# A change to a kernel

A Trainium2 kernel in raw Bass. Each change is traced through the code before it is run; then its result is given, and at the end why.

## The inputs

From the reference program:

~~~python
D_MODEL = 1024
BATCH = 1
SEQ = 512
DEPTH = 2
DEC_BATCH = 1
DEC_SEQ = 256
PAST_LEN = 128
GRID_W = 64
NORM_EPS = 1e-6
GLA_HEADS = 4
GLA_DK = 64
GLA_DV = 128
GLA_RANK = 16
GLA_GATE_NORM = 16.0
GLA_CHUNK = 64
FNET_GROUPS = 4
FNET_GW = 128
ATTN_HEADS = 8
KV_HEADS = 2
HEAD_DIM = 128
ROPE_THETA = 10000.0
Q_BLOCK = 128
FFN_HIDDEN = -(-8 * D_MODEL // (3 * 256)) * 256
AB_IN = 2 * GLA_HEADS * GLA_DK + 2 * GLA_HEADS * GLA_DV + 2 * GLA_RANK + FNET_GROUPS * FNET_GW
AB_OUT = GLA_HEADS * GLA_DV + FNET_GROUPS * FNET_GW
C_IN = (ATTN_HEADS + 2 * KV_HEADS) * HEAD_DIM
kernel_name = 'hybrid_gla_fnet_axial_gqa_encoder'
_drawn_inputs = setup_inputs
def setup_inputs(seed: int = 0) -> dict:
    key = jax.random.key(seed)
    ks = jax.random.split(key, 24)
    ne = (DEPTH + 1) // 2
    no = DEPTH // 2
    f32 = jnp.float32
    def nrm(k, shape, scale):
        return jax.random.normal(k, shape, f32) * scale
    def gain(k, shape):
        return 1.0 + 0.01 * jax.random.normal(k, shape, f32)
    return {
        'x_prompt': nrm(ks[0], (BATCH, SEQ, D_MODEL), 1.0),
        'x_sample': nrm(ks[1], (DEC_BATCH, DEC_SEQ, D_MODEL), 1.0),
        'ab_norm': gain(ks[2], (ne, D_MODEL)),
        'ab_w_in': nrm(ks[3], (ne, D_MODEL, AB_IN), D_MODEL ** -0.5),
        'gla_up_f': nrm(ks[4], (ne, GLA_RANK, GLA_HEADS * GLA_DK), GLA_RANK ** -0.5),
        'gla_bias_f': nrm(ks[5], (ne, GLA_HEADS * GLA_DK), 0.1),
        'gla_up_b': nrm(ks[6], (ne, GLA_RANK, GLA_HEADS * GLA_DK), GLA_RANK ** -0.5),
        'gla_bias_b': nrm(ks[7], (ne, GLA_HEADS * GLA_DK), 0.1),
        'gla_out_norm': gain(ks[8], (ne, GLA_DV)),
        'ab_w_out': nrm(ks[9], (ne, AB_OUT, D_MODEL), AB_OUT ** -0.5),
        'c_norm': gain(ks[10], (no, D_MODEL)),
        'c_w_in': nrm(ks[11], (no, D_MODEL, C_IN), D_MODEL ** -0.5),
        'c_q_norm': gain(ks[12], (no, HEAD_DIM)),
        'c_k_norm': gain(ks[13], (no, HEAD_DIM)),
        'c_w_out': nrm(ks[14], (no, ATTN_HEADS * HEAD_DIM, D_MODEL), (ATTN_HEADS * HEAD_DIM) ** -0.5),
        'ffn_norm': gain(ks[15], (DEPTH, D_MODEL)),
        'ffn_w_gate': nrm(ks[16], (DEPTH, D_MODEL, FFN_HIDDEN), D_MODEL ** -0.5),
        'ffn_w_up': nrm(ks[17], (DEPTH, D_MODEL, FFN_HIDDEN), D_MODEL ** -0.5),
        'ffn_w_down': nrm(ks[18], (DEPTH, FFN_HIDDEN, D_MODEL), FFN_HIDDEN ** -0.5),
    }
def setup_inputs(seed=0):
    import zlib
    import numpy as np
    out = dict(_drawn_inputs(seed))
    spreads = {}
    factors = {'ab_norm': 5.455,
     'gla_bias_f': 4.393,
     'gla_bias_b': 4.549,
     'gla_out_norm': 8.0,
     'c_norm': 8.0,
     'c_q_norm': 23.482,
     'c_k_norm': 8.0,
     'ffn_norm': 5.987}
    for name, (base, spread) in spreads.items():
        noise = np.random.default_rng([zlib.crc32(name.encode()), seed]).standard_normal(out[name].shape)
        drawn = base * np.exp(spread * noise) if base else spread * noise
        out[name] = __import__('jax').numpy.asarray(drawn.astype(out[name].dtype))
    for name, factor in factors.items():
        out[name] = (out[name] * factor).astype(out[name].dtype)
    return out
~~~

## The kernel

This version passes the check below. Parts that the changes do not touch are left out, as marked.

~~~python
from contextlib import ExitStack
import numpy as np
import concourse.bass as bass
import concourse.mybir as mybir
from concourse.alu_op_type import AluOpType as ALU
ACT = mybir.ActivationFunctionType
F32 = mybir.dt.float32
F32R = mybir.dt.float32r
AX = mybir.AxisListType
P = 128
D = 1024
KT = D // P
SEQ, DEC = 512, 256
TOK = SEQ + DEC
TT = TOK // P
HALF = TOK // 2
HT = TT // 2
EPS = 1e-6
HEADS, DK, DV, RANK, CHUNK = 4, 64, 128, 16, 64
NCH = TOK // CHUNK
GATE_NORM = 16.0
FG, FW = 4, 128
AH, KVH, HD = 8, 2, 128
FFN = 2816
FT = FFN // P
CHUNKS = (8, 8, 6)
assert sum(CHUNKS) == FT
ROPE_THETA, GRID_W = 10000.0, 64
SLOT = KT * P
C_Q, C_K, C_V = 0, HEADS * DK, 2 * HEADS * DK
C_R = C_V + HEADS * DV
C_L = C_R + HEADS * DV
C_F = C_L + 2 * RANK
AB_UNITS = ([("l", 0, C_L)] + [("q", j, C_Q + P * j) for j in range(2)] + [("k", j, C_K + P * j) for j in range(2)]
            + [("v", j, C_V + P * j) for j in range(4)] + [("r", j, C_R + P * j) for j in range(4)]
            + [("f", j, C_F + P * j) for j in range(4)])
C_UNITS = ([("k", j, (AH + j) * HD) for j in range(KVH)] + [("v", j, (AH + KVH + j) * HD) for j in range(KVH)]
           + [("q", j, j * HD) for j in range(AH)])
QK = [(n, kind, j) for n, (kind, j, _) in enumerate(C_UNITS) if kind != "v"]
SEGMENTS = [("load", KT), ("ab", len(AB_UNITS)), ("fnet", 6), ("ab_out", KT)]
for _l in range(2):
    if _l:
        SEGMENTS += [("c", len(C_UNITS)), ("c_out", KT)]
    for _c, _t in enumerate(CHUNKS):
        SEGMENTS += [(f"gate_up{_l}{_c}", 2 * _t), (f"down{_l}{_c}", KT)]
SEGMENTS += [("store", KT)]
BASE, _n = {}, 0
for _name, _k in SEGMENTS:
    BASE[_name] = _n
    _n += _k
N_WEIGHTS = BASE["store"] - KT
FNET_END = BASE["ab_out"]
CHAIN = {"ab": 0, "o": 1, "ffn0": 1 + HEADS, "c": 2 + HEADS, "qk": 3 + HEADS, "ffn1": 3 + HEADS + len(QK)}
COL = {"ab": 0, "ffn0": KT, "c": 2 * KT, "ffn1": 3 * KT, "out": 4 * KT, "qn": 4 * KT + 1, "kn": 4 * KT + 2,
       "bias": 4 * KT + 3, "eps": 4 * KT + 7}
N_COL = 4 * KT + 8
SEQS = ((0, SEQ // CHUNK), (SEQ // CHUNK, NCH))
STATES = ([(c, c + 1, c == a) for a, b in SEQS for c in range(a, b - 1)],
          [(c, c - 1, c == b - 1) for a, b in SEQS for c in range(b - 1, a, -1)])
NS = len(STATES[0])
FIRSTS = ({a for a, _ in SEQS}, {b - 1 for _, b in SEQS})
STEPS, ITEMS, LAST_STEP = [], [], []
# ... lines 63 to 68 left out
HEAD_STEPS = len(STEPS) // AH
PLAN = {}
def _put(slot, *event):
    PLAN.setdefault(slot, []).append(event)
UNIT_OF = [n for n, _, _ in QK]
LAG = 3
for _i, (_n, _kind, _j) in enumerate(QK):
    _at = 8 * (_n + 1)
    if _kind == "q":
        for _r in range(HEAD_STEPS):
            _t = _j * HEAD_STEPS + _r
            _put(_at + 11 + _r + LAG, "flip", _t)
            if _t in LAST_STEP:
                _put(_at + 12 + _r + LAG, "values", LAST_STEP.index(_t))
                _put(_at + 13 + _r + LAG, "result", LAST_STEP.index(_t))
for _i, (_n, _kind, _j) in enumerate(QK):
    _at = 8 * (_n + 1)
    if _kind == "q":
        for _r in range(HEAD_STEPS):
            _put(_at + 11 + _r, "scores", _j * HEAD_STEPS + _r)
            _put(_at + 12 + _r, "softmax", _j * HEAD_STEPS + _r)
    _put(_at + 2, "sums", _i)
    _put(_at + (4 if _kind == "q" else 5), "turn", _i, 0)
    _put(_at + (6 if _kind == "q" else 5), "turn", _i, 1)
    _put(_at + 8, "split", _i)
SLOTS = max(PLAN) + 1
def broadcasts(g):
    return g + 1 if g < CHAIN["qk"] + KVH else CHAIN["qk"] + KVH + (g == CHAIN["ffn1"])
def reads(n):
    return n + 1 - max(0, min(n + 1, FNET_END) - BASE["fnet"])
def trunk_kernel(nc, x_prompt, x_sample, ab_w_in, ab_w_out, c_w_in, c_w_out, w_gate, w_up, w_down,
                 columns, up_pad, tables, rope, dft, y_prompt, y_sample):
    ctx = ExitStack()
    with ctx:
        place = [-(-nc.sbuf_base // 32) * 32]
        def at(name, shape, offset, dt=F32):
            return nc.alloc_sbuf_tensor_at(name, [P, *shape], dt, offset=offset)
        def fresh(nbytes):
            place[0] += -(-nbytes // 32) * 32
            return place[0] - -(-nbytes // 32) * 32
        KB3 = TOK * 4
        x = at("x", [KT, TOK], fresh(KT * KB3))
        A = fresh(2 * KT * KB3)
        B = fresh(2 * KT * KB3)
        Dreg = fresh(32768)
        Treg = fresh(6 * KB3)
# ... lines 115 to 132 left out
        pairA = at("pair_a", [KT, 2, TOK], A, F32R)
        pairB = at("pair_b", [KT, 2, TOK], B, F32R)
        T = [at(f"t{j}", [TOK], Treg + j * KB3) for j in range(6)]
# ... lines 136 to 148 left out
        kintok = at("kintok", [2, TT, 2, P], A + 6 * KB3)
        state = at("state", [NCH, 2, P], A + 10 * KB3)
        fpair = at("fpair", [2, 2, TOK], Dreg + 4 * KB3, F32R)
        wave = at("wave", [2, FG, TT, 2 * FW], A, F32R)
        kpair = at("kpair", [KVH, 2, TOK], Dreg, F32R)
        v_c = at("v_c", [TT, KVH * HD], Dreg + 4 * KB3)
        ropes = at("ropes", [2, TOK], Dreg + 6 * KB3)
        probs = [T[5], sumsq, upw]
        probs = [probs[0][:, 0:SEQ], probs[1][:, 0:SEQ], probs[2][:, :, :].rearrange("p a b -> p (a b)")]
        probsT = at("probs_t", [4, SEQ], Dreg + 8 * KB3)
        unit_ps = ctx.enter_context(nc.psum_tensor("unit_ps", [P, 2, 2, 512], F32))
        misc_ps = ctx.enter_context(nc.psum_tensor("misc_ps", [P, 4, 512], F32))
        def ups(n):
            return unit_ps[:, n % 2, :, 0:HALF]
        def two(ap):
            return ap.rearrange("p (a b) -> p a b", a=2)
        def sem(name):
            return ctx.enter_context(nc.semaphore(name))
        x_landed = [sem(f"x_landed{j}") for j in range(2)]
# ... lines 168 to 199 left out
        pT_done, pT_read, pv_done, pv_hi, pv_lo = (sem("pT_done"), sem("pT_read"), sem("pv_done"), sem("pv_hi"),
                                                   sem("pv_lo"))
        y_stored = sem("y_stored")
        def flip_bank(j):
            return misc_ps[:, 2, :] if j % 2 == 0 else unit_ps[:, 1, 0, :]
        values_bank = unit_ps[:, 1, 1, :]
        def wave_product(eng, i):
            if i < FG * HT - 1:
                eng.wait_ge(wave_done, i + 1)
            else:
                eng.wait_ge(unit_done, BASE["fnet"] + 1)
        def token_product(eng, part, g):
            if g < FG - 1:
                eng.wait_ge(y_done, (FG - 1) * part + g + 1)
            else:
                eng.wait_ge(unit_done, BASE["fnet"] + 5 + part)
        block = ctx.enter_context(nc.Block())
        @block.sync
        def _(sp):
            sp.dma_start(x_tok[:, 0:SEQ // P, :], x_prompt.rearrange("(m p) d -> p m d", p=P)).then_inc(x_landed[0], 16)
            sp.dma_start(x_tok[:, SEQ // P:, :], x_sample.rearrange("(m p) d -> p m d", p=P)).then_inc(x_landed[1], 16)
            def weights(w, src, kt, slot=None):
                s = w % 2 if slot is None else slot
                if slot is not None or w >= 2:
                    sp.wait_ge(lo_split, w - 1)
                sp.dma_start(raw[:, s, 0:kt, :], src.rearrange("(k p) n -> p k n", p=P)).then_inc(weights_landed[s], 16)
            def columns_of(w0, mat, count, kt):
                with sp.Fori(0, count // 2) as i:
                    for s in range(2):
                        weights(w0 + s + 2 * i, mat[:, bass.ds((2 * i + s) * P, P)], kt, slot=(w0 + s) % 2)
            for n, (_, _, c) in enumerate(AB_UNITS):
                weights(n, ab_w_in[:, c:c + P], KT)
            for j in range(6):
                w = BASE["fnet"] - KT + j
                sp.wait_ge(lo_split, w - 1)
                sp.dma_start(raw[:, w % 2, :, :], dft[j].rearrange("p (k n) -> p k n", k=KT)).then_inc(
                    weights_landed[w % 2], 16)
            columns_of(BASE["ab_out"] - KT, ab_w_out, KT, KT)
            for layer in range(2):
                if layer:
                    for n, (_, _, c) in enumerate(C_UNITS):
                        weights(BASE["c"] - KT + n, c_w_in[:, c:c + P], KT)
                    columns_of(BASE["c_out"] - KT, c_w_out, KT, KT)
                first = 0
                for c, tiles in enumerate(CHUNKS):
                    w0 = BASE[f"gate_up{layer}{c}"] - KT
                    with sp.Fori(0, tiles) as i:
                        for s, mat in enumerate((w_gate, w_up)):
                            weights(w0 + s + 2 * i, mat[layer][:, bass.ds((first + i) * P, P)], KT, slot=(w0 + s) % 2)
                    columns_of(BASE[f"down{layer}{c}"] - KT, w_down[layer][first * P:(first + tiles) * P, :], KT, tiles)
                    first += tiles
            for n in range(KT):
                sp.wait_ge(unit_read, reads(BASE["store"] + n))
                sl = slice(n * P, (n + 1) * P)
                sp.dma_start(y_prompt[:, sl].rearrange("(m p) d -> p m d", p=P),
                             y_tok[:, 0:SEQ // P, sl]).then_inc(y_stored, 16)
                sp.dma_start(y_sample[:, sl].rearrange("(m p) d -> p m d", p=P),
                             y_tok[:, SEQ // P:, sl]).then_inc(y_stored, 16)
            sp.wait_ge(y_stored, 32 * KT)
        @block.tensor
        def _(pe):
            def product3(out, w_hi, w_lo, m_hi, m_lo, start, stop):
                pe.matmul(out, w_hi, m_hi, start=start, stop=False)
                pe.matmul(out, w_hi, m_lo, start=False, stop=False)
                return pe.matmul(out, w_lo, m_hi, start=False, stop=stop)
            def linear(n, slot, pair, kt, waits, middle=None):
                pe.wait_ge(lo_split, n - KT + 1)
                pe.wait_ge(unit_read, waits[2])
                pe.wait_ge(waits[0], waits[1] - 1)
                for k in range(kt):
                    if k == kt - 1:
                        pe.wait_ge(waits[0], waits[1])
                    for h in range(2):
                        last = product3(unit_ps[:, slot, h, 0:HALF], whi[:, slot, k, :], wlo[:, slot, k, :],
                                        pair[:, k, 0, h * HALF:(h + 1) * HALF], pair[:, k, 1, h * HALF:(h + 1) * HALF],
                                        k == 0, k == kt - 1)
                last.then_inc(unit_done, 1)
            def linear_tokens(n, pair, waits):
                slot = n % 2
                pe.wait_ge(lo_split, n - KT + 1)
                pe.wait_ge(unit_read, waits[2])
                pe.wait_ge(waits[0], waits[1])
                for m in range(TT):
                    out = unit_ps[:, slot, m // HT, (m % HT) * P:(m % HT + 1) * P]
                    for k in range(KT):
                        last = product3(out, pair[:, k, 0, m * P:(m + 1) * P], pair[:, k, 1, m * P:(m + 1) * P],
                                        whi[:, slot, k, :], wlo[:, slot, k, :], k == 0, k == KT - 1)
                last.then_inc(unit_done, 1)
            def column_sums(g, squares):
                for m in range(TT):
                    last = pe.matmul(misc_ps[:, 0, 2 * m:2 * m + 2], squares[:, m * P:(m + 1) * P], ones[:, :],
                                     start=True, stop=True)
                last.then_inc(colsum_done, 1)
            def broadcast(g):
                pe.wait_ge(inv_done, g + 1)
                if g:
                    pe.wait_ge(bc_read, broadcasts(g) - 1)
                for m in range(TT):
                    last = pe.matmul(misc_ps[:, 1 + m // HT, (m % HT) * P:(m % HT + 1) * P],
                                     inv[:, g % 2, m:m + 1].to_broadcast([P, P]), ident, start=True, stop=True)
                last.then_inc(bc_done, 1)
            def trunk_norm(g, r):
                pe.wait_ge(sq_summed, KT * (r + 1))
                column_sums(g, sumsq)
                broadcast(g)
# ... lines 305 to 308 left out
            for n in range(KT):
                if n >= 2:
                    pe.wait_ge(unit_read, reads(n - 2))
                for m in range(TT):
                    last = pe.transpose(unit_ps[:, n % 2, m // HT, (m % HT) * P:(m % HT + 1) * P],
                                        x_tok[:, m, n * P:(n + 1) * P], ident)
                last.then_inc(unit_done, 1)
            for j, (kind, _, _) in enumerate(AB_UNITS):
                n = BASE["ab"] + j
                waits = (h_lo, KT, reads(n - 2))
                if kind == "v":
                    linear_tokens(n, pairA, waits)
                else:
                    linear(n, n % 2, pairA, KT, waits)
                if j == 0:
                    trunk_norm(CHAIN["ab"], 0)
# ... lines 325 to 360 left out
                def scores(m):
                    if d or m:
                        pe.wait_ge(att_masked, TT * d + m)
                    for h in range(HEADS):
                        last = pe.matmul(misc_ps[:, 2, h * P:(h + 1) * P], kin[:, h // 2, m * P:(m + 1) * P],
                                         qpad[:, h, m * P:(m + 1) * P], start=True, stop=True)
                    last.then_inc(att_done, 1)
# ... lines 368 to 434 left out
            last.then_inc(unit_done, 1)
            def out_projection(seg, pair, ready, count, kt):
                n0 = BASE[seg]
                with pe.Fori(0, KT // 2) as i:
                    for s in range(2):
                        linear(n0 + s + 2 * i, (n0 + s) % 2, pair, kt, (ready, count, reads(n0 + s - 2) + 2 * i))
            def ffn(layer, g, r, pair, acts):
                done = FT * layer
                for c, tiles in enumerate(CHUNKS):
                    n0 = BASE[f"gate_up{layer}{c}"]
                    def gate_up(i, between=None):
                        for s in range(2):
                            linear(n0 + s + 2 * i, (n0 + s) % 2, pair, KT,
                                   (h_lo, KT * (r + 1), reads(n0 + s - 2) + 2 * i))
                            if s == 0 and between:
                                between()
                    gate_up(0, (lambda: trunk_norm(g, r)) if c == 0 else None)
                    with pe.Fori(1, tiles) as i:
                        gate_up(i)
                    done += tiles
                    out_projection(f"down{layer}{c}", acts, act_lo, done, tiles)
            out_projection("ab_out", pairB, mixed_lo, HEADS + 2 * FG, KT)
            ffn(0, CHAIN["ffn0"], 1, pairA, pairB)
            def head_sums(i):
                pe.wait_ge(qk_sq, i + 1)
                bank = 3 if QK[i][1] == "q" else 0
                if i:
                    pe.wait_ge(rot_read, 2 * i)
                for m in range(TT):
                    last = pe.matmul(misc_ps[:, bank, 2 * m:2 * m + 2], T[1][:, m * P:(m + 1) * P], ones[:, :],
                                     start=True, stop=True)
                last.then_inc(colsum_done, 1)
            def turn(i, half):
                pe.wait_ge(qk_gain, i + 1)
                pe.wait_ge(root_done, CHAIN["qk"] + i + 1)
                if QK[i][1] == "q" and half:
                    pe.wait_ge(rot_read, 2 * i + 1)
                bank = 0 if QK[i][1] == "k" and half else 3
                pe.matmul(misc_ps[:, bank, 0:HALF], rot, T[2 + i % 2][:, half * HALF:(half + 1) * HALF],
                          start=True, stop=True).then_inc(rot_done, 1)
            def attention_scores(j):
                _, h, s0, ln, qt = STEPS[j]
                pe.wait_ge(qk_lo, KVH + h + 1)
                if j >= 2:
                    pe.wait_ge(s_exp, j - 1)
                q = slice(s0 + qt * P, s0 + (qt + 1) * P)
                kv = h // (AH // KVH)
                last = product3(misc_ps[:, j % 2, 0:ln], pairB[:, h, 0, q], pairB[:, h, 1, q],
                                kpair[:, kv, 0, s0:s0 + ln], kpair[:, kv, 1, s0:s0 + ln], True, True)
                last.then_inc(s_done, 1)
            def flip(j):
                ln = STEPS[j][3]
                pe.wait_ge(s_norm, j + 1)
                if j >= 2:
                    pe.wait_ge(pT_read, j - 1)
                for m in range(ln // P):
                    last = pe.transpose(flip_bank(j)[:, m * P:(m + 1) * P], probs[j % 3][:, m * P:(m + 1) * P], ident)
                last.then_inc(pT_done, 1)
            def values(a):
                h, s0, ln = ITEMS[a]
                kv = h // (AH // KVH)
                pe.wait_ge(pT_read, LAST_STEP[a] + 1)
                if a:
                    pe.wait_ge(pv_lo, a)
                for m in range(ln // P):
                    last = pe.matmul(values_bank[:, 0:ln], v_c[:, s0 // P + m, kv * HD:(kv + 1) * HD],
                                     probsT[:, m, 0:ln], start=m == 0, stop=m == ln // P - 1)
                last.then_inc(pv_done, 1)
            def between(slot):
                for what, i, *half in PLAN.get(slot, ()):
                    if what == "sums":
                        head_sums(i)
                    elif what == "turn":
                        if QK[i][1] == "k" and not half[0]:
                            broadcast(CHAIN["qk"] + i)
                        turn(i, *half)
                    elif what == "scores":
                        attention_scores(i)
                    elif what == "flip":
                        flip(i)
                    elif what == "values":
                        values(i)
            pe.wait_ge(unit_read, reads(BASE["c"] - 1))
            for j, (kind, _, _) in enumerate(C_UNITS):
                n = BASE["c"] + j
                pe.wait_ge(lo_split, n - KT + 1)
                for slot in range(8):
# ... lines 522 to 524 left out
                    if j and slot == 4:
                        pe.wait_ge(unit_read, reads(n - 1))
                    if kind == "v":
                        for q in range(6 * slot, 6 * slot + 6):
                            m, k = q // KT, q % KT
                            last = product3(unit_ps[:, 0, half, (m % HT) * P:(m % HT + 1) * P],
                                            pairA[:, k, 0, m * P:(m + 1) * P], pairA[:, k, 1, m * P:(m + 1) * P],
                                            whi[:, n % 2, k, :], wlo[:, n % 2, k, :], k == 0, k == KT - 1)
                    else:
                        for k in (2 * (slot % 4), 2 * (slot % 4) + 1):
                            if j == 0:
                                pe.wait_ge(h_lo, 2 * KT + k + 1)
                            tokens = slice(half * HALF, (half + 1) * HALF)
                            last = product3(unit_ps[:, 0, half, 0:HALF], whi[:, n % 2, k, :], wlo[:, n % 2, k, :],
                                            pairA[:, k, 0, tokens], pairA[:, k, 1, tokens], k == 0, k == KT - 1)
                    if slot % 4 == 3:
                        last.then_inc(unit_done if half else half_done, 1)
                    if j == 0 and slot == 4:
                        trunk_norm(CHAIN["c"], 2)
                    between(8 * j + slot)
            for slot in range(8 * len(C_UNITS), SLOTS):
                between(slot)
            pe.wait_ge(pv_lo, len(ITEMS))
            out_projection("c_out", pairB, pv_lo, len(ITEMS), KT)
            ffn(1, CHAIN["ffn1"], 3, pairA, pairB)
            for f in range(KT):
                n = BASE["store"] + f
                pe.wait_ge(unit_read, max(reads(n - 2), reads(BASE["store"] - KT + f)))
                for m in range(TT):
                    last = pe.transpose(unit_ps[:, n % 2, m // HT, (m % HT) * P:(m % HT + 1) * P],
                                        x[:, f, m * P:(m + 1) * P], ident)
                last.then_inc(unit_done, 1)
        @block.scalar
        def _(act):
# ... lines 559 to 561 left out
            def split_hi(w, slot=None, turn=None):
                s = w % 2 if slot is None else slot
                act.wait_ge(weights_landed[s], 16 * ((w // 2 if turn is None else turn) + 1))
                if slot is not None or w >= 2:
                    act.wait_ge(unit_done, w - 2 + KT + 1)
                act.activation(whi[:, s, :, :], raw[:, s, :, :], ACT.Copy).then_inc(hi_split, 1)
            def ahead(n):
                if n - KT + 2 < N_WEIGHTS:
                    split_hi(n - KT + 2)
            def ahead_loop(n0, s, i):
                w = n0 - KT + 2 + s
                split_hi(w + 2 * i, slot=w % 2, turn=w // 2 + i)
            def finish(f, n_read, r, gain, pair, tile):
                if not isinstance(f, int) or f:
                    act.wait_ge(sq_summed, f)
                act.wait_ge(unit_read, n_read)
                act.activation(pair[:, tile, 0, :], x[:, tile, :], ACT.Copy,
                               scale=cols[:, bass.ds(COL[gain] + tile, 1)] if not isinstance(tile, int)
                               else cols[:, COL[gain] + tile:COL[gain] + tile + 1]).then_inc(h_hi, 1)
                act.activation(T[2][:, :], x[:, tile, :], ACT.Square).then_inc(sq_ready, 1)
            def root_of(g, width):
                act.wait_ge(colsum_done, g + 1)
                act.activation(root[:, g % 2, :], misc_ps[:, 0, 0:2 * TT:2], ACT.Sqrt, scale=1.0 / width,
                               bias=cols[:, COL["eps"]:COL["eps"] + 1]).then_inc(root_done, 1)
# ... lines 586 to 591 left out
            for j, (kind, k, _) in enumerate(AB_UNITS):
# ... lines 593 to 605 left out
                if kind == "r":
                    act.wait_ge(unit_read, reads(n))
                    act.activation(r_ab[:, k, :], r_ab[:, k, :], ACT.Silu).then_inc(r_silu, 1)
            act.wait_ge(pad_zeroed, 4)
# ... lines 610 to 629 left out
            def head_squares(h):
                act.wait_ge(o_read, 2 * TT)
                if h >= 2:
                    act.wait_ge(colsum_done, CHAIN["o"] + h - 1)
                act.activation(T[2 + h % 2][:, :], o_ab[:, h, :], ACT.Square).then_inc(osq_ready, 1)
                root_of(CHAIN["o"] + h, DV)
            head_squares(0)
            for h in range(HEADS):
                if h + 1 < HEADS:
                    head_squares(h + 1)
                act.wait_ge(o_gated, h + 1)
                act.activation(pairB[:, h, 0, :], T[4][:, :], ACT.Copy).then_inc(mixed_hi, 1)
            def group_hi(g):
                if g >= 2:
                    act.wait_ge(wave_done, HT * (g - 1))
                act.activation(fpair[:, g % 2, 0, :], f_ab[:, g, :], ACT.Copy).then_inc(f_hi, 1)
# ... lines 646 to 656 left out
            for part, (s0, ln) in enumerate(((0, SEQ), (SEQ, DEC))):
                if part:
                    ahead(BASE["fnet"] + 5)
                for g in range(FG):
                    token_product(act, part, g)
                    act.activation(pairB[:, HEADS + g, 0, s0:s0 + ln], misc_ps[:, g, 0:ln], ACT.Copy).then_inc(mixed_hi, 1)
            def out_projection(seg, r=None, gain=None, pair=None):
                n0 = BASE[seg]
                if seg == "down12":
                    for s in range(KT - 2):
                        ahead(n0 + s)
                    return
                with act.Fori(0, KT // 2) as i:
                    for s in range(2):
                        ahead_loop(n0, s, i)
                        if r is not None:
                            finish(KT * r + s + 2 * i, reads(n0 + s) + 2 * i, r, gain, pair, s + 2 * i)
            def ffn(layer, g, acts, nxt):
                root_of(g, D)
                done = FT * layer
                for c, tiles in enumerate(CHUNKS):
                    n0 = BASE[f"gate_up{layer}{c}"]
                    with act.Fori(0, tiles) as i:
                        ahead_loop(n0, 0, i)
                        act.wait_ge(unit_read, reads(n0) + 2 * i)
                        act.activation(T[0][:, :], T[0][:, :], ACT.Silu).then_inc(silu_done, 1)
                        ahead_loop(n0, 1, i)
                        act.wait_ge(prod_done, done + 1 + i)
                        act.activation(acts[:, i, 0, :], T[1][:, :], ACT.Copy).then_inc(act_hi, 1)
                    done += tiles
                    out_projection(f"down{layer}{c}", *(nxt if c == 2 and nxt else ()))
            out_projection("ab_out", 1, "ffn0", pairA)
            ffn(0, CHAIN["ffn0"], pairB, (2, "c", pairA))
            def head_evacuate(i, n):
                if i:
                    act.wait_ge(qk_sum, i)
                act.activation(T[1][:, :], T[0][:, :], ACT.Square).then_inc(qk_sq, 1)
                if i >= 2:
                    act.wait_ge(rot_done, 2 * (i - 1))
                    act.wait_ge(qk_cos, i - 1)
                col = COL["qn" if QK[i][1] == "q" else "kn"]
                act.activation(T[2 + i % 2][:, :], T[0][:, :], ACT.Copy, scale=cols[:, col:col + 1]).then_inc(qk_gain, 1)
            def head_root(i):
                g = CHAIN["qk"] + i
                bank = 3 if QK[i][1] == "q" else 0
                act.wait_ge(colsum_done, g + 1)
                act.wait_ge(inv_done, g - 1)
                act.activation(root[:, g % 2, :], misc_ps[:, bank, 0:2 * TT:2], ACT.Sqrt, scale=1.0 / HD,
                               bias=cols[:, COL["eps"]:COL["eps"] + 1]).then_inc(root_done, 1)
            def head_hi(i):
                if QK[i][1] == "k":
                    act.wait_ge(bc_read, broadcasts(CHAIN["qk"] + i))
                else:
                    act.wait_ge(qk_sum, i + 1)
                pair = kpair[:, QK[i][2]] if QK[i][1] == "k" else pairB[:, QK[i][2]]
                act.activation(pair[:, 0, :], T[4][:, :], ACT.Copy).then_inc(qk_hi, 1)
            def exponentials(j):
                _, h, s0, ln, qt = STEPS[j]
                act.wait_ge(s_neg, j + 1)
                if j >= 3:
                    act.wait_ge(pT_done, j - 2)
                act.activation(probs[j % 3][:, 0:ln], misc_ps[:, j % 2, 0:ln], ACT.Exp,
                               scale=q_scale[:, h, s0 // P + qt:s0 // P + qt + 1], bias=negmax[:, j % 2, 1:2],
                               accum_out=expsum[:, j % 2, 0:1]).then_inc(s_exp, 1)
            def flipped(j):
                a, _, _, ln, qt = STEPS[j]
                act.wait_ge(pT_done, j + 1)
                if a:
                    act.wait_ge(pv_done, a)
                act.activation(probsT[:, 0:ln // P, qt * P:(qt + 1) * P],
                               flip_bank(j)[:, 0:ln].rearrange("p (m q) -> p m q", q=P), ACT.Copy).then_inc(pT_read, 1)
            def result_hi(a):
                h, s0, ln = ITEMS[a]
                act.wait_ge(pv_done, a + 1)
                act.activation(pairB[:, h, 0, s0:s0 + ln], values_bank[:, 0:ln], ACT.Copy).then_inc(pv_hi, 1)
            root_of(CHAIN["c"], D)
            for slot in range(SLOTS):
                j = slot // 8 - 1
                if slot % 8 == 0 and 0 <= j < len(C_UNITS):
                    ahead(BASE["c"] + j)
                    if j in UNIT_OF:
                        act.wait_ge(unit_read, reads(BASE["c"] + j))
                        head_evacuate(UNIT_OF.index(j), BASE["c"] + j)
                for what, i, *half in PLAN.get(slot, ()):
# ... lines 741 to 753 left out
        def _(dve):
            def split_lo(w, slot=None):
                s = w % 2 if slot is None else slot
                dve.wait_ge(hi_split, w + 1)
                dve.tensor_tensor(wlo[:, s, :, :], raw[:, s, :, :], whi[:, s, :, :].bitcast(F32), ALU.subtract).then_inc(
                    lo_split, 1)
            def ahead(n):
                if n - KT + 2 < N_WEIGHTS:
                    split_lo(n - KT + 2)
            def ahead_loop(n0, s, i):
                w = n0 - KT + 2 + s
                split_lo(w + 2 * i, slot=w % 2)
            def gain_lo(f, gain, pair, tile):
                dve.wait_ge(h_hi, f + 1)
                col = (cols[:, COL[gain] + tile:COL[gain] + tile + 1] if isinstance(tile, int)
                       else cols[:, bass.ds(COL[gain] + tile, 1)])
                dve.scalar_tensor_tensor(pair[:, tile, 1, :], x[:, tile, :], col, pair[:, tile, 0, :].bitcast(F32),
                                         ALU.mult, ALU.subtract).then_inc(h_lo, 1)
            def inverse(g):
                dve.wait_ge(root_done, g + 1)
                if g >= 2:
                    dve.wait_ge(bc_done, broadcasts(g - 2))
                dve.reciprocal(inv[:, g % 2, :], root[:, g % 2, :]).then_inc(inv_done, 1)
            def trunk_norm(g):
                inverse(g)
                dve.wait_ge(inv_done, g + 1)
                dve.tensor_copy(inv_tok[:, :], inv[:, g % 2, :]).then_inc(inv_copied, 1)
                dve.wait_ge(bc_done, broadcasts(g))
                dve.tensor_copy(rstd[:, :, :], misc_ps[:, 1:3, 0:HALF]).then_inc(bc_read, 1)
                dve.wait_ge(bc_read, broadcasts(g))
            def token_major(n, out):
                for h in range(2):
                    last = dve.tensor_tensor(out[:, h * HT:(h + 1) * HT, :],
                                             unit_ps[:, n % 2, h, 0:HALF].rearrange("p (m e) -> p m e", m=HT),
                                             inv_tok[:, h * HT:(h + 1) * HT].unsqueeze(2).to_broadcast([P, HT, P]), ALU.mult)
                last.then_inc(unit_read, 1)
            dve.memset(ones[:, :], 1.0).then_inc(const_ready, 1)
            dve.memset(reset[:, :, :], 1.0).then_inc(reset_ready, 1)
            dve.wait_ge(reset_ready, 1)
            dve.memset(reset[:, 0, 0:TOK:CHUNK], 0.0).then_inc(reset_ready, 1)
            dve.memset(reset[:, 1, CHUNK - 1:TOK:CHUNK], 0.0).then_inc(reset_ready, 1)
            split_lo(0)
            split_lo(1)
# ... lines 797 to 861 left out
                def masked(m):
                    dve.wait_ge(att_done, TT * d + m + 1)
                    if d or m >= 2:
                        dve.wait_ge(o_done, TT * d + m - 1 if m else TT * d)
                    dve.tensor_tensor(T[m % 2][:, 0:HEADS * P].rearrange("p (h i) -> p h i", h=HEADS),
                                      misc_ps[:, 2, :].rearrange("p (h i) -> p h i", h=HEADS),
                                      mask[:, d, :].unsqueeze(1).to_broadcast([P, HEADS, P]), ALU.mult).then_inc(att_masked, 1)
# ... lines 869 to 883 left out
            for h in range(HEADS):
# ... lines 885 to 888 left out
                if h:
                    dve.wait_ge(o_gated, h)
                dve.tensor_tensor(two(T[5][:, :]), two(o_ab[:, h, :]), misc_ps[:, 1:3, 0:HALF], ALU.mult).then_inc(bc_read, 1)
                dve.wait_ge(bc_read, g + 1)
                if h:
# ... lines 894 to 896 left out
                dve.wait_ge(mixed_hi, h + 1)
                dve.tensor_tensor(pairB[:, h, 1, :], T[4][:, :], pairB[:, h, 0, :].bitcast(F32), ALU.subtract).then_inc(mixed_lo, 1)
            def group_lo(g):
                dve.wait_ge(f_hi, g + 1)
                dve.tensor_tensor(fpair[:, g % 2, 1, :], f_ab[:, g, :], fpair[:, g % 2, 0, :].bitcast(F32),
                                  ALU.subtract).then_inc(f_lo, 1)
# ... lines 903 to 913 left out
            for part, (s0, ln) in enumerate(((0, SEQ), (SEQ, DEC))):
                if part:
                    ahead(BASE["fnet"] + 5)
                for g in range(FG):
                    dve.wait_ge(mixed_hi, HEADS + FG * part + g + 1)
                    dve.tensor_tensor(pairB[:, HEADS + g, 1, s0:s0 + ln], misc_ps[:, g, 0:ln],
                                      pairB[:, HEADS + g, 0, s0:s0 + ln].bitcast(F32), ALU.subtract).then_inc(mixed_lo, 1)
            def out_projection(seg, r=None, gain=None, pair=None):
                n0 = BASE[seg]
                dve.wait_ge(unit_read, reads(n0 - 1))
                def add(n, slot, tile):
                    dve.wait_ge(unit_done, n + 1)
                    dve.tensor_tensor(two(x[:, tile, :]), unit_ps[:, slot, :, 0:HALF], two(x[:, tile, :]),
                                      ALU.add).then_inc(unit_read, 1)
                if seg == "down12":
                    for s in range(KT):
                        add(n0 + s, (n0 + s) % 2, s)
                        ahead(n0 + s)
                    return
                with dve.Fori(0, KT // 2) as i:
                    for s in range(2):
                        add(n0 + s + 2 * i, (n0 + s) % 2, s + 2 * i)
                        ahead_loop(n0, s, i)
                        if r is not None:
                            gain_lo(KT * r + s + 2 * i, gain, pair, s + 2 * i)
            def ffn(layer, g, nxt):
                trunk_norm(g)
                done = FT * layer
                for c, tiles in enumerate(CHUNKS):
                    n0 = BASE[f"gate_up{layer}{c}"]
                    def gate_up(i, earlier=True):
                        dve.wait_ge(unit_done, n0 + 1 + 2 * i)
                        if earlier:
                            dve.wait_ge(prod_done, done + i)
                        dve.tensor_tensor(two(T[0][:, :]), ups(n0), rstd[:, :, :], ALU.mult).then_inc(unit_read, 1)
                        ahead_loop(n0, 0, i)
                        dve.wait_ge(unit_done, n0 + 2 + 2 * i)
                        if earlier:
                            dve.wait_ge(act_lo, done + i)
                        dve.tensor_tensor(two(T[1][:, :]), ups(n0 + 1), rstd[:, :, :], ALU.mult).then_inc(unit_read, 1)
                        ahead_loop(n0, 1, i)
                    gate_up(0, done > 0)
                    with dve.Fori(1, tiles) as i:
                        gate_up(i)
                    done += tiles
                    out_projection(f"down{layer}{c}", *(nxt if c == 2 and nxt else ()))
            out_projection("ab_out", 1, "ffn0", pairA)
            ffn(0, CHAIN["ffn0"], (2, "c", pairA))
            def evacuate_half(j, half):
                n, (kind, k, _) = BASE["c"] + j, C_UNITS[j]
                ps = unit_ps[:, 0, half, 0:HALF]
                dve.wait_ge(unit_done if half else half_done, n + 1 if half else j + 1)
                if kind == "v":
                    tiles = slice(half * HT, (half + 1) * HT)
                    done = dve.tensor_tensor(v_c[:, tiles, k * HD:(k + 1) * HD], ps.rearrange("p (m e) -> p m e", m=HT),
                                             inv_tok[:, tiles].unsqueeze(2).to_broadcast([P, HT, P]), ALU.mult)
                else:
                    if not half and UNIT_OF.index(j):
                        dve.wait_ge(qk_gain, UNIT_OF.index(j))
                    done = dve.tensor_tensor(T[0][:, half * HALF:(half + 1) * HALF], ps, rstd[:, half, :], ALU.mult)
                done.then_inc(unit_read if half else half_read, 1)
            def head_inverse(i):
                g = CHAIN["qk"] + i
                if QK[i][1] == "k":
                    inverse(g)
                    return
                dve.wait_ge(root_done, g + 1)
                dve.reciprocal(q_scale[:, QK[i][2], :], root[:, g % 2, :]).then_inc(inv_done, 1)
                dve.wait_ge(inv_done, g + 1)
                dve.tensor_scalar(q_scale[:, QK[i][2], :], q_scale[:, QK[i][2], :], HD ** -0.5, None,
                                  ALU.mult).then_inc(q_scaled, 1)
            def turned(i, half):
                tokens = slice(half * HALF, (half + 1) * HALF)
                bank = 0 if QK[i][1] == "k" and half else 3
                dve.wait_ge(rot_done, 2 * i + half + 1)
                dve.tensor_tensor(T[1][:, tokens], misc_ps[:, bank, 0:HALF], ropes[:, 1, tokens], ALU.mult).then_inc(rot_read, 1)
                if QK[i][1] == "k" and half:
                    dve.wait_ge(qk_sum, i + 1)
                    dve.wait_ge(bc_done, broadcasts(CHAIN["qk"] + i))
                    dve.tensor_tensor(two(T[4][:, :]), two(T[4][:, :]), misc_ps[:, 1:3, 0:HALF], ALU.mult).then_inc(bc_read, 1)
            def largest(j):
                _, h, s0, ln, qt = STEPS[j]
                dve.wait_ge(s_done, j + 1)
                if j >= 2:
                    dve.wait_ge(s_exp, j - 1)
                dve.reduce_max(negmax[:, j % 2, 0:1], misc_ps[:, j % 2, 0:ln], AX.X).then_inc(s_max, 1)
                dve.wait_ge(s_max, j + 1)
                dve.tensor_scalar(negmax[:, j % 2, 1:2], negmax[:, j % 2, 0:1],
                                  q_scale[:, h, s0 // P + qt:s0 // P + qt + 1], -1.0, ALU.mult, ALU.mult).then_inc(s_neg, 1)
            def normalized(j):
                ln = STEPS[j][3]
                dve.wait_ge(s_exp, j + 1)
                dve.reciprocal(expsum[:, j % 2, 1:2], expsum[:, j % 2, 0:1]).then_inc(s_inv, 1)
                dve.wait_ge(s_inv, j + 1)
                dve.tensor_scalar(probs[j % 3][:, 0:ln], probs[j % 3][:, 0:ln], expsum[:, j % 2, 1:2], None,
                                  ALU.mult).then_inc(s_norm, 1)
            def result_lo(a):
                h, s0, ln = ITEMS[a]
                dve.wait_ge(pv_hi, a + 1)
                dve.tensor_tensor(pairB[:, h, 1, s0:s0 + ln], values_bank[:, 0:ln],
                                  pairB[:, h, 0, s0:s0 + ln].bitcast(F32), ALU.subtract).then_inc(pv_lo, 1)
            trunk_norm(CHAIN["c"])
            dve.wait_ge(rope_landed, 16)
# ... lines 1017 to 1044 left out
        def _(pool):
            def sum_squares(f):
                pool.wait_ge(sq_ready, f + 1)
                pool.tensor_tensor(sumsq[:, :], sumsq[:, :], T[2][:, :], ALU.add).then_inc(sq_summed, 1)
            def squares(r, g_last):
                if g_last is not None:
                    pool.wait_ge(colsum_done, g_last + 1)
                pool.memset(sumsq[:, :], 0.0).then_inc(sum_zeroed, 1)
                pool.wait_ge(sum_zeroed, r + 1)
                if r == 0:
                    for f in range(KT):
                        if f:
                            pool.wait_ge(sq_summed, f)
                        sum_squares(f)
                    return
                with pool.Fori(0, KT) as i:
                    pool.wait_ge(sq_summed, KT * r + i)
                    sum_squares(KT * r + i)
# ... lines 1063 to 1073 left out
            def ffn(layer):
                done = FT * layer
                for c, tiles in enumerate(CHUNKS):
                    n0 = BASE[f"gate_up{layer}{c}"]
                    with pool.Fori(0, tiles) as i:
                        pool.wait_ge(silu_done, done + 1 + i)
                        pool.wait_ge(unit_read, reads(n0 + 1) + 2 * i)
                        pool.tensor_tensor(T[1][:, :], T[0][:, :], T[1][:, :], ALU.mult).then_inc(prod_done, 1)
                        pool.wait_ge(act_hi, done + 1 + i)
                        pool.tensor_tensor(pairB[:, i, 1, :], T[1][:, :], pairB[:, i, 0, :].bitcast(F32),
                                           ALU.subtract).then_inc(act_lo, 1)
                    done += tiles
# ... lines 1086 to 1091 left out
            for i, (_, kind, k) in enumerate(QK):
                pair = kpair[:, k] if kind == "k" else pairB[:, k]
                pool.wait_ge(qk_gain, i + 1)
                if i:
                    pool.wait_ge(qk_lo, i)
                pool.tensor_tensor(T[4][:, :], T[2 + i % 2][:, :], ropes[:, 0, :], ALU.mult).then_inc(qk_cos, 1)
                pool.wait_ge(qk_cos, i + 1)
                pool.wait_ge(rot_read, 2 * i + 2)
                pool.tensor_tensor(T[4][:, :], T[4][:, :], T[1][:, :], ALU.add).then_inc(qk_sum, 1)
                pool.wait_ge(qk_hi, i + 1)
                pool.tensor_tensor(pair[:, 1, :], T[4][:, :], pair[:, 0, :].bitcast(F32), ALU.subtract).then_inc(qk_lo, 1)
            pool.wait_ge(pT_done, len(STEPS))
            squares(3, CHAIN["c"])
            ffn(1)
def _tables():
    ident = np.eye(P)
    i = np.arange(P)
    same = (i[:, None] // CHUNK) == (i[None, :] // CHUNK)
    forward = same & (i[:, None] <= i[None, :])
    backward = same & (i[:, None] >= i[None, :])
    rot = np.zeros((P, P))
    q = HD // 4
    for half in (0, HD // 2):
        for k in range(q):
            rot[half + q + k, half + k] = -1.0
            rot[half + k, half + q + k] = 1.0
    return np.concatenate([ident, forward, backward, rot], axis=1).astype(np.float32)
def _rope():
    half = HD // 2
    inv = (np.float32(ROPE_THETA) ** (-np.arange(0, half, 2, dtype=np.float32) / np.float32(half))).astype(np.float32)
    t = np.concatenate([np.arange(SEQ), np.arange(DEC)])
    out = []
    for fn in (np.cos, np.sin):
        rows = []
        for d in range(HD):
            pos = (t // GRID_W if d < half else t % GRID_W).astype(np.float32)
            rows.append(fn(pos * inv[d % (half // 2)]))
        out.append(np.stack(rows))
    return np.concatenate(out, axis=1).astype(np.float32)
def _dft():
    def cs(n):
        k = np.outer(np.arange(n), np.arange(n)) % n
        return np.cos(2 * np.pi * k / n), np.sin(2 * np.pi * k / n)
# ... lines 1135 to 1144 left out
def kernel(x_prompt, x_sample, ab_norm, ab_w_in, gla_up_f, gla_bias_f, gla_up_b, gla_bias_b, gla_out_norm, ab_w_out,
# ... lines 1146 to 1148 left out
    def tiles(v):
        return np.asarray(v).reshape(-1, P).T
# ... lines 1151 to 1167 left out
    args = [nc.dram_tensor(k, v.shape, mybir.dt.from_np(v.dtype), kind="ExternalInput").ap() for k, v in arrays.items()]
    for name, n in (("out_prompt", SEQ), ("out_sample", DEC)):
        args.append(nc.dram_tensor(name, (n, D), F32, kind="ExternalOutput").ap())
# ... lines 1171 to 1174 left out
~~~

## The check

Each version is built for the chip and then run in the instruction-level simulator with its race detector on. The run must end, and the outputs must be finite and agree with the reference within bounds. A version can fail by a data race, a semaphore race, a deadlock, NaN or inf, wrong values, a read of memory that it has not written, or a refusal by the build. The simulator fills memory that was never written with NaN and refuses most reads of bytes that still belong to an earlier tile. The race detector takes semaphore waits and drains, with what follows from them, as order. Queue order serves between TensorE's matmuls and transposes, except in the row-tile case below; on another engine it does not order a compute instruction's write after an earlier compute instruction's read, whatever the distance. It also counts as data races, when nothing orders them, two engines on one PSUM bank and 32-partition quadrant, reads included; two matmuls from different row tiles of one tiling mode into one bank and quadrant; and two Pool instructions in which different Q7 cores both read or both write the same 16 partitions, the cores being counted from each operand's start partition. A wait on an engine's compute instruction covers its earlier compute instructions. Most reads of SBUF or PSUM bytes last written under another tensor's name are refused, padding included.

## Change 1, to the kernel above

~~~diff
--- before.py
+++ after.py
@@ -34,9 +34,10 @@
 AB_UNITS = ([("l", 0, C_L)] + [("q", j, C_Q + P * j) for j in range(2)] + [("k", j, C_K + P * j) for j in range(2)]
             + [("v", j, C_V + P * j) for j in range(4)] + [("r", j, C_R + P * j) for j in range(4)]
             + [("f", j, C_F + P * j) for j in range(4)])
+EARLY_UNITS, EARLY_KT = 3, AH - 3
 C_UNITS = ([("k", j, (AH + j) * HD) for j in range(KVH)] + [("v", j, (AH + KVH + j) * HD) for j in range(KVH)]
-           + [("q", j, j * HD) for j in range(AH)])
-QK = [(n, kind, j) for n, (kind, j, _) in enumerate(C_UNITS) if kind != "v"]
+           + [("q", j, j * HD) for j in range(AH)] + [("o", j, j * P) for j in range(EARLY_UNITS)])
+QK = [(n, kind, j) for n, (kind, j, _) in enumerate(C_UNITS) if kind in "qk"]
 SEGMENTS = [("load", KT), ("ab", len(AB_UNITS)), ("fnet", 6), ("ab_out", KT)]
 for _l in range(2):
     if _l:
@@ -79,8 +80,8 @@
             _t = _j * HEAD_STEPS + _r
             _put(_at + 11 + _r + LAG, "flip", _t)
             if _t in LAST_STEP:
-                _put(_at + 12 + _r + LAG, "values", LAST_STEP.index(_t))
-                _put(_at + 13 + _r + LAG, "result", LAST_STEP.index(_t))
+                _put(_at + 13 + _r + LAG, "values", LAST_STEP.index(_t))
+                _put(_at + 14 + _r + LAG, "result", LAST_STEP.index(_t))
 for _i, (_n, _kind, _j) in enumerate(QK):
     _at = 8 * (_n + 1)
     if _kind == "q":
@@ -155,7 +156,8 @@
         ropes = at("ropes", [2, TOK], Dreg + 6 * KB3)
         probs = [T[5], sumsq, upw]
         probs = [probs[0][:, 0:SEQ], probs[1][:, 0:SEQ], probs[2][:, :, :].rearrange("p a b -> p (a b)")]
-        probsT = at("probs_t", [4, SEQ], Dreg + 8 * KB3)
+        probsT = [at("probs_t", [4, SEQ], Dreg + 8 * KB3),
+                  at("sample_t", [11, TOK], Treg + 5 * KB3)[:, 0:11:10, SEQ:TOK]]
         unit_ps = ctx.enter_context(nc.psum_tensor("unit_ps", [P, 2, 2, 512], F32))
         misc_ps = ctx.enter_context(nc.psum_tensor("misc_ps", [P, 4, 512], F32))
         def ups(n):
@@ -237,9 +239,14 @@
             columns_of(BASE["ab_out"] - KT, ab_w_out, KT, KT)
             for layer in range(2):
                 if layer:
-                    for n, (_, _, c) in enumerate(C_UNITS):
-                        weights(BASE["c"] - KT + n, c_w_in[:, c:c + P], KT)
-                    columns_of(BASE["c_out"] - KT, c_w_out, KT, KT)
+                    for n, (kind, _, c) in enumerate(C_UNITS):
+                        if kind == "o":
+                            weights(BASE["c"] - KT + n, c_w_out[0:EARLY_KT * P, c:c + P], EARLY_KT)
+                        else:
+                            weights(BASE["c"] - KT + n, c_w_in[:, c:c + P], KT)
+                    for n in range(KT):
+                        first = EARLY_KT if n < EARLY_UNITS else 0
+                        weights(BASE["c_out"] - KT + n, c_w_out[first * P:, n * P:(n + 1) * P], KT - first)
                 first = 0
                 for c, tiles in enumerate(CHUNKS):
                     w0 = BASE[f"gate_up{layer}{c}"] - KT
@@ -498,7 +505,7 @@
                     pe.wait_ge(pv_lo, a)
                 for m in range(ln // P):
                     last = pe.matmul(values_bank[:, 0:ln], v_c[:, s0 // P + m, kv * HD:(kv + 1) * HD],
-                                     probsT[:, m, 0:ln], start=m == 0, stop=m == ln // P - 1)
+                                     probsT[a % 2][:, m, 0:ln], start=m == 0, stop=m == ln // P - 1)
                 last.then_inc(pv_done, 1)
             def between(slot):
                 for what, i, *half in PLAN.get(slot, ()):
@@ -531,12 +538,16 @@
                                             pairA[:, k, 0, m * P:(m + 1) * P], pairA[:, k, 1, m * P:(m + 1) * P],
                                             whi[:, n % 2, k, :], wlo[:, n % 2, k, :], k == 0, k == KT - 1)
                     else:
-                        for k in (2 * (slot % 4), 2 * (slot % 4) + 1):
+                        kt = EARLY_KT if kind == "o" else KT
+                        moving = pairB if kind == "o" else pairA
+                        for k in range(kt * (slot % 4) // 4, kt * (slot % 4 + 1) // 4):
+                            if kind == "o":
+                                pe.wait_ge(pv_lo, 2 * (k + 1))
                             if j == 0:
                                 pe.wait_ge(h_lo, 2 * KT + k + 1)
                             tokens = slice(half * HALF, (half + 1) * HALF)
                             last = product3(unit_ps[:, 0, half, 0:HALF], whi[:, n % 2, k, :], wlo[:, n % 2, k, :],
-                                            pairA[:, k, 0, tokens], pairA[:, k, 1, tokens], k == 0, k == KT - 1)
+                                            moving[:, k, 0, tokens], moving[:, k, 1, tokens], k == 0, k == kt - 1)
                     if slot % 4 == 3:
                         last.then_inc(unit_done if half else half_done, 1)
                     if j == 0 and slot == 4:
@@ -545,7 +556,10 @@
             for slot in range(8 * len(C_UNITS), SLOTS):
                 between(slot)
             pe.wait_ge(pv_lo, len(ITEMS))
-            out_projection("c_out", pairB, pv_lo, len(ITEMS), KT)
+            for j in range(KT):
+                n = BASE["c_out"] + j
+                first = EARLY_KT if j < EARLY_UNITS else 0
+                linear(n, n % 2, pairB[:, first:, :, :], KT - first, (pv_lo, len(ITEMS), reads(n - 2)))
             ffn(1, CHAIN["ffn1"], 3, pairA, pairB)
             for f in range(KT):
                 n = BASE["store"] + f
@@ -721,9 +735,9 @@
             def flipped(j):
                 a, _, _, ln, qt = STEPS[j]
                 act.wait_ge(pT_done, j + 1)
-                if a:
-                    act.wait_ge(pv_done, a)
-                act.activation(probsT[:, 0:ln // P, qt * P:(qt + 1) * P],
+                if a >= 2:
+                    act.wait_ge(pv_done, a - 1)
+                act.activation(probsT[a % 2][:, 0:ln // P, qt * P:(qt + 1) * P],
                                flip_bank(j)[:, 0:ln].rearrange("p (m q) -> p m q", q=P), ACT.Copy).then_inc(pT_read, 1)
             def result_hi(a):
                 h, s0, ln = ITEMS[a]
@@ -967,6 +981,9 @@
                     tiles = slice(half * HT, (half + 1) * HT)
                     done = dve.tensor_tensor(v_c[:, tiles, k * HD:(k + 1) * HD], ps.rearrange("p (m e) -> p m e", m=HT),
                                              inv_tok[:, tiles].unsqueeze(2).to_broadcast([P, HT, P]), ALU.mult)
+                elif kind == "o":
+                    done = dve.tensor_tensor(x[:, k, half * HALF:(half + 1) * HALF], ps,
+                                             x[:, k, half * HALF:(half + 1) * HALF], ALU.add)
                 else:
                     if not half and UNIT_OF.index(j):
                         dve.wait_ge(qk_gain, UNIT_OF.index(j))
@@ -1100,7 +1117,7 @@
                 pool.tensor_tensor(T[4][:, :], T[4][:, :], T[1][:, :], ALU.add).then_inc(qk_sum, 1)
                 pool.wait_ge(qk_hi, i + 1)
                 pool.tensor_tensor(pair[:, 1, :], T[4][:, :], pair[:, 0, :].bitcast(F32), ALU.subtract).then_inc(qk_lo, 1)
-            pool.wait_ge(pT_done, len(STEPS))
+            pool.wait_ge(pv_done, len(ITEMS))
             squares(3, CHAIN["c"])
             ffn(1)
 def _tables():
~~~

### Trace

1. Hunks in order.
   - `C_UNITS` gains three "o" units, 12 → 15, and `QK` keeps only q and k.
   - "values" and "result" move one slot later.
   - `probsT` becomes two buffers; the odd one is `sample_t`, rows 0 and 10, columns 512:768, from `Treg + 5 * KB3`.
   - SP loads 5 k-tiles for "o" units and 3 or 8 for `c_out`.
   - `values` and `flipped` index `probsT[a % 2]`, and `flipped` now waits `pv_done` ≥ a-1 from a = 2.
   - PE runs "o" units on `pairB` with `pv_lo` waits, and `c_out` is unrolled.
   - DVE evacuates "o" units into `x`.
   - Pool waits `pv_done` instead of `pT_done` before `squares(3)`.

2. Layout of `sample_t`. Row 0, columns 512:768, is the tail of T[5]. Row 10 starts at Treg + 15*KB3, nine KB3 (27648 bytes) past the end of T. What lies there is in left-out lines 115 to 132. The Pool wait on `pv_done` fits the tail of `sumsq`. `probs[0]` and `probs[1]` take only 0:SEQ of T[5] and `sumsq`, so under that layout the bytes are disjoint. The verdict does not rest on it. ACT writes the bytes under `sample_t` before PE reads them under that name.

3. Do odd items fit two rows? With prompt and sample items alternating (as `pv_lo, 2 * (k + 1)` implies), an odd item has ln = 256 and ln//P = 2 rows. Item 3 overwrites item 1's buffer after `pv_done` ≥ 2, and those two increments come from items 0 and 1. Item 2 waits for ≥ 1, which is item 0. Both reuses are closed by `act.wait_ge(pv_done, a - 1)`.

4. k ranges of an "o" unit, kt = 5: the quarters are 0:1, 1:2, 2:3, 3:5. Every quarter has a product, start falls at k = 0 and stop at k = 4. The waits reach `pv_lo` ≥ 10, items 0 to 9, heads 0 to 4. Head 4 is unit index 8, so `_at` = 72. With six steps a head (four prompt query tiles, two sample), its last result is at 72+14+5+3 = 94, before slot 96 where the first "o" unit begins. No cycle appears there.

5. Partial weights. For "o" units only raw tiles 0:5 are loaded, while `split_hi` copies all 8. Tiles 5:8 hold earlier finite data under the same name `raw`, and PE reads only tiles 0:5. The `c_out` units 0 to 2 use rows from 5*128 with 3 tiles, matching `pairB[:, first:, :, :]`. The sums complete 5 + 3 heads.

6. Evacuation into `x`. The three "o" adds cover `x` tiles 0 to 2, and the later `c_out` adds take the remainder. DVE's `out_projection` begins with `dve.wait_ge(unit_read, reads(n0 - 1))`, which orders its adds after the last evacuation, provided that evacuation exists.

7. Does every slot loop reach the new units? `SLOTS = max(PLAN) + 1`. The last q unit is n = 11, so `_at` = 96. Its "split" is at 104, the last flip at 96+11+5+3 = 115, the last values at 117 and the last result at 118. Nothing in PLAN is later, so SLOTS = 119. The STEPS lines are left out, but six steps a head follow from TT = 6 query tiles and the `q_scale` index.

8. PE side: its main loop runs 8*15 = 120 slots, 0 to 119, calling `between` for each. The following `range(120, 119)` is empty and loses nothing, since PLAN ends at 118. PE therefore issues all of unit 14.

9. ACT side: `for slot in range(SLOTS)` with `j = slot // 8 - 1`, and `ahead(BASE["c"] + j)` when `slot % 8 == 0`. First trip: j = 0 at slot 8. Middle: j = 11 at slot 96. Then j = 12 at 104 and j = 13 at 112. Unit j = 14 needs slot 120, but the loop ends at 118. In the version before, the last unit j = 11 needed slot 96 of 118, so the short loop did no harm. Now `ahead(BASE["c"] + 14)` is never issued.

10. Which split is lost? `split_hi(n - KT + 2)` with n = c+14 is the weight of unit c+16, the second `c_out` unit. Call its index W. Later splits continue from `c_out`, whose first `ahead_loop` takes W+1, so `hi_split` stays one short. The waits count absolutely: `dve.wait_ge(hi_split, w + 1)`.

11. If DVE omits its matching split too, its `split_lo(W+1)` waits for `hi_split` ≥ W+2, while ACT has given W+1. ACT's next split, W+2, needs its weight landed. SP loads that only after `lo_split` ≥ W+1, and `lo_split` is W. SP, ACT and DVE then wait in a cycle.

12. DVE's slot loop is in left-out lines 1017 to 1044. If it has the same SLOTS bound, half 1 of unit 14, finished by PE in slot 119, has no evacuation slot either. `unit_read` then never reaches reads(c+14), and DVE stops at `dve.wait_ge(unit_read, reads(n0 - 1))`, waiting for an increment only it could give. PE would also stop at `c_out` unit 1, with `reads(n - 2)` = reads(c+14).

13. Could DVE do its part elsewhere? Then split_lo(W) would pass on the late `hi_split` and work with a stale `whi`. Later absolute counts would still end one short: the last `split_lo` asks for `hi_split` = N_WEIGHTS against N_WEIGHTS-1 increments. That also ends in a hang. A race or stale weights on the way is possible only in that case.

14. The remaining place is Pool: `pv_done` ≥ len(ITEMS) is met at values slot 117, so it does not block. The buffer changes held up. The fault is the uncovered slot 120: ACT misses a split on every schedule, and DVE probably misses its last evacuation. The forecast is a hang around the start of `c_out`.

Verdict before the run: it deadlocks (chance of passing: 7 in 100).

### Result

The version deadlocked.

~~~text
DeadlockException: Deadlock detected!
simulate(): machine quiescent with 6 timeline(s) still parked — deadlock:
  Core 0: DVE waits for an instruction of its own.
  The program has branches, so an instruction said to be still to come may never run.
  Core 0: DVE is stuck at I-9522 (RegisterMove, just after kernel.py:1030): unit_read (Sem109) is 115 and must be >= 116. DVE I-9531 (TensorTensor, kernel.py:940) would add 1, but comes 4 instructions after this wait, on the same engine; 33 more instructions would add to it.
  Core 0: PL is stuck at I-10123 (TensorTensor, kernel.py:1065): sq_ready (Sem112) is 24 and must be >= 25. ACT I-7871 (Activation, kernel.py:595) would add 1, but comes 3 instructions after I-10312, where ACT is stuck; 1 more instruction would add to it.
  Core 0: ACT is stuck at I-10312 (FusedRegOps, just before kernel.py:592): unit_read (Sem109) is 115 and must be >= 117. DVE I-9531 (TensorTensor, kernel.py:940) would add 1, but comes 4 instructions after I-9522, where DVE is stuck; 33 more instructions would add to it.
  Core 0: PE is stuck at I-5415 (EventSemaphore, just before kernel.py:269): lo_split (Sem107) is 115 and must be >= 116. DVE I-9541 (TensorTensor, kernel.py:772) would add 1, but comes 6 instructions after I-9522, where DVE is stuck; 23 more instructions would add to it.
  Core 0: SP is stuck at I-364 (DMACopy, kernel.py:227): lo_split (Sem107) is 115 and must be >= 116. DVE I-9541 (TensorTensor, kernel.py:772) would add 1, but comes 6 instructions after I-9522, where DVE is stuck; 23 more instructions would add to it.
~~~

## Trying a fix

Steps 9 and 12 found it: DVE's `unit_read` 115 against 116, `reads(121)`, lacks unit 121's evacuation. `SLOTS` must cover slot 120. ACT, past `split_hi(116)` and waiting for 117, shows PE finished unit 122 in the same `unit_ps` slot 0: `reads(n - 2)` there must cover unit 121.

~~~diff
--- before.py
+++ after.py
@@ -93,5 +93,5 @@
     _put(_at + (6 if _kind == "q" else 5), "turn", _i, 1)
     _put(_at + 8, "split", _i)
-SLOTS = max(PLAN) + 1
+SLOTS = max(max(PLAN) + 1, 8 * (len(C_UNITS) + 1))
 def broadcasts(g):
     return g + 1 if g < CHAIN["qk"] + KVH else CHAIN["qk"] + KVH + (g == CHAIN["ffn1"])
@@ -560,5 +560,6 @@
                 n = BASE["c_out"] + j
                 first = EARLY_KT if j < EARLY_UNITS else 0
-                linear(n, n % 2, pairB[:, first:, :, :], KT - first, (pv_lo, len(ITEMS), reads(n - 2)))
+                linear(n, n % 2, pairB[:, first:, :, :], KT - first,
+                       (pv_lo, len(ITEMS), max(reads(n - 2), reads(BASE["c_out"] - 1))))
             ffn(1, CHAIN["ffn1"], 3, pairA, pairB)
             for f in range(KT):
~~~

With 128 slots ACT issues weight 115's split at slot 120, and DVE likely its `split_lo` and unit 121's evacuation, so `unit_read` reaches 116. PE's first `c_out` unit then waits for that evacuation before reusing slot 0, an overwrite the hang hid. DVE needs nothing of `c_out` to evacuate, so no cycle arises. The left-out DVE loop, and the ownership of `sample_t`'s row 10, remain the risks; a pass is likely. Chance of passing: 86 in 100.

The patched version passed the check.

The pass confirms that with slot 120 reached and slot 0 guarded the run ends with right values, though not on a chip. That DVE's left-out loop follows `SLOTS` was a guess, which the run bears out. By the code both hunks are needed: the bound lets unit 121's evacuation be issued, and the wait orders unit 122 after it. In the printed lines slots 121 to 127 hold no work. The change stays whole; PE gives up only the start of unit 122 before unit 121's evacuation. Neither hunk was run alone.

## Why change 1 failed

An increment that comes only behind the wait that needs it, on the same engine, never arrives. The loop bounded by `SLOTS` therefore has to reach the last unit's evacuation and not just the last planned event. Before the change 12 units needed slot 96 of 118. A chip would hang as well.

The second rule: a product that overwrites a PSUM slot must be ordered after that slot's last reader, which need not belong to the unit two before. Formerly `c_out` began at 119, in slot 1.

The trace in hindsight. The verdict was right; steps 7, 9 and 12 decided it. The cycle of SP, ACT and DVE in step 11 is not the one that formed: DVE parked before any `c_out` split, at `unit_read` ≥ 116, and ACT in `finish`, at `unit_read` ≥ 117. Step 12's PE stop at `reads(n - 2)` is false: `lo_split` ≥ 116 comes first. Steps 12 and 13 guessed at DVE's left-out loop; the message shows that the evacuation was lost. Step 4's six steps a head rested on left-out lines.

The trace missed the second fault; step 13 looks only at the weights. Every unit of the `C_UNITS` loop uses `unit_ps` slot 0, as does `c_out` unit 122, yet PE waited only for reads(120) = 115. The overwrite of unit 121's unread sums thus came on the way to this very hang. With the evacuation never issued it had no reader to race with; with the longer loop alone it would have had one.

To carry over. When units are added to a pipeline whose engines loop over separately bounded slots, check that every engine's loop reaches the last unit's split and evacuation, and recheck which PSUM slot the following segment starts in when the count changes parity.
